# A change to a kernel

A Trainium2 kernel in Tile. Each change is traced through the code before it is run; then its result is given, and at the end why.

## The inputs

From the reference program:

~~~python
D_MODEL = 2048
BATCH = 1
SEQ = 256
DEPTH = 2
HEAD_DIM = 128
N_HEADS_TOTAL = D_MODEL // HEAD_DIM
N_HEADS_C = N_HEADS_TOTAL // 4
N_HEADS_A = (N_HEADS_TOTAL - N_HEADS_C) // 2
N_HEADS_B = N_HEADS_TOTAL - N_HEADS_C - N_HEADS_A
DIFF_QK_DIM = HEAD_DIM // 2
WIDTH_A = N_HEADS_A * HEAD_DIM
WIDTH_B = N_HEADS_B * HEAD_DIM
WIDTH_C = N_HEADS_C * HEAD_DIM
MIX_WIDTH = WIDTH_A + WIDTH_B + WIDTH_C
IN_COLS = 3 * WIDTH_A + 3 * WIDTH_B + 2 * WIDTH_C
DILATION_PATTERNS = ((128, 1), (512, 4), (2048, 16))
BLK = 128
CHUNK = 128
ROPE_THETA = 500000.0
ROPE_FRACTION = 4
FFN_DIM = 5632
CONV_WIDTH = 3
EPS = 1e-6
kernel_name = "hybrid_dilated_diff_sgu_convffn"
_first_inputs = setup_inputs
_narrow_inputs = setup_inputs
~~~

The reference program's inputs, by name, type and shape:

~~~text
x: float32 [1, 256, 2048]
norm_mix: float32 [2, 2048]
w_in: float32 [2, 2048, 5632]
lambda_q1: float32 [2, 64]
lambda_k1: float32 [2, 64]
lambda_q2: float32 [2, 64]
lambda_k2: float32 [2, 64]
diff_subln: float32 [2, 128]
sgu_ln_g: float32 [2, 512]
sgu_ln_b: float32 [2, 512]
sgu_w: float32 [2, 4, 128, 128]
sgu_b: float32 [2, 4, 128]
w_out: float32 [2, 2048, 2048]
norm_ffn: float32 [2, 2048]
w_up: float32 [2, 2048, 11264]
conv_w: float32 [2, 3, 11264]
conv_b: float32 [2, 11264]
w_down: float32 [2, 5632, 2048]
norm_final: float32 [2048]
~~~

## The kernel

This version passes the check below.

~~~python
import math
from collections import defaultdict
from contextlib import ExitStack
import numpy as np
import concourse.bass as bass
import concourse.tile as tile
from concourse import mybir
from concourse._compat import with_exitstack
F32 = mybir.dt.float32
F32R = mybir.dt.float32r
AF = mybir.ActivationFunctionType
ALU = mybir.AluOpType
D = 2048
S = 256
L = 2
NA, NB, NC_ = 6, 6, 4
FFN = 5632
EPS = 1e-6
KT = D // 128
FT = FFN // 128
GROUPS = (16, 16, 12)
NEG = -1.0e30
COL = {"qa": 0, "ka": 768, "va": 1536, "qb": 2304, "kb": 3072, "vb": 3840, "u": 4608, "v": 5120}
UNITS = [
    ("V", "vb", 0, 512), ("V", "vb", 512, 256),
    ("H", "b", 0), ("V", "va", 0, 512),
    ("H", "b", 1), ("V", "va", 512, 256),
    ("H", "b", 2), ("H", "a", 0), ("H", "b", 3), ("V", "v", 0, 512),
    ("H", "b", 4), ("H", "a", 1), ("H", "b", 5),
    ("H", "a", 2), ("H", "a", 3), ("H", "a", 4), ("H", "a", 5),
    ("U", 0), ("U", 1),
]
MIX = [("b", h) for h in range(NB)] + [("a", h) for h in range(NA)] + [("c", h) for h in range(NC_)]
MIX_ROW = {"a": 0, "b": NA * 128, "c": (NA + NB) * 128}
def in_blocks():
    out = []
    for u in UNITS:
        if u[0] == "V":
            c0, n = COL[u[1]] + u[2], u[3]
            kk = 2048 // n
            out += [("V", c0, n, k, kk) for k in range(0, KT, kk)]
        elif u[0] == "H":
            out += [("T", COL["q" + u[1]] + 128 * u[2]), ("T", COL["k" + u[1]] + 128 * u[2])]
        else:
            out += [("T", COL["u"] + 256 * u[1]), ("T", COL["u"] + 256 * u[1] + 128)]
    return out
@with_exitstack
def trunk(ctx, tc, x, w_in, w_out, w_up, w_dn, w_dn3, gains, subln, lam_v, ln, sgu_w, sgu_b, conv, rope, amask, bmask,
          ident_d, out):
    nc = tc.nc
    MM = nc.tensor.matmul
    ACT = nc.scalar.activation
    TT = nc.vector.tensor_tensor
    STT = nc.vector.scalar_tensor_tensor
    PTT = nc.gpsimd.tensor_tensor
    const = ctx.enter_context(tc.tile_pool(name="const", bufs=1))
    lay = ctx.enter_context(tc.tile_pool(name="lay", bufs=1))
    big = ctx.enter_context(tc.tile_pool(name="big", bufs=1))
    wr_p = ctx.enter_context(tc.tile_pool(name="wr", bufs=3))
    wh_p = ctx.enter_context(tc.tile_pool(name="wh", bufs=3))
    wl_p = ctx.enter_context(tc.tile_pool(name="wl", bufs=3))
    tmp = ctx.enter_context(tc.tile_pool(name="tmp", bufs=2))
    vp = ctx.enter_context(tc.tile_pool(name="vp", bufs=1))
    pp = ctx.enter_context(tc.tile_pool(name="pp", bufs=2, space=bass.MemoryType.PSUM))
    sp = ctx.enter_context(tc.tile_pool(name="sp", bufs=2, space=bass.MemoryType.PSUM))
    tp = ctx.enter_context(tc.tile_pool(name="tp", bufs=2, space=bass.MemoryType.PSUM))
    xT = big.tile([128, KT, S], F32, name="xT")
    hH = big.tile([128, KT, S], F32R, name="hH")
    hL = big.tile([128, KT, S], F32R, name="hL")
    gH = big.tile([128, KT, S], F32R, name="gH")
    gL = big.tile([128, KT, S], F32R, name="gL")
    gain_t = const.tile([128, 2 * L + 1, KT], F32, name="gain_t")
    subln_t = const.tile([128, L], F32, name="subln_t")
    nlam = const.tile([128, L], F32, name="nlam")
    am = const.tile([128, 384], F32, name="am")
    bm = const.tile([128, 256], F32, name="bm")
    ident = const.tile([128, 128], F32, name="ident")
    ones = const.tile([128, 128], F32, name="ones")
    eps_t = const.tile([128, 1], F32, name="eps_t")
    kz = [[const.tile([128, S], F32, name=f"kz{i}{j}") for j in range(2)] for i in range(2)]
    accs = {}
    rstd_b = const.tile([128, S], F32, name="rstd_b")
    rstd_t = const.tile([128, 2], F32, name="rstd_t")
    blocks = []
    for l in range(L):
        for i in range(len(in_blocks())):
            blocks.append(w_in[l, i])
        for i in range(16):
            blocks.append(w_out[l, i])
        f0 = 0
        for g, n in enumerate(GROUPS):
            for i in range(2 * f0, 2 * (f0 + n)):
                blocks.append(w_up[l, i])
            for i in range(16):
                blocks.append(w_dn[l, g, i] if n == 16 else w_dn3[l, i])
            f0 += n
    NBLK = len(blocks)
    raw, wH, wL = {}, {}, {}
    def load(i, part=None):
        if i >= NBLK:
            return
        n = blocks[i].shape[-1]
        if i not in raw:
            raw[i] = wr_p.tile([128, 2048], F32, tag="raw", name="raw")
        c = slice(0, n) if part is None else part
        nc.sync.dma_start(out=raw[i][:, c], in_=blocks[i][:, c])
    def split(i, part=None):
        if i >= NBLK:
            return
        n = blocks[i].shape[-1]
        r = raw[i]
        if i not in wH:
            wH[i] = wh_p.tile([128, 2048], F32R, tag="wh", name="wh")
            wL[i] = wl_p.tile([128, 2048], F32R, tag="wl", name="wl")
        c = slice(0, n) if part is None else part
        nc.scalar.copy(wH[i][:, c], r[:, c])
        TT(wL[i][:, c], r[:, c], wH[i].bitcast(F32)[:, c], op=ALU.subtract)
        if c.stop == n:
            raw.pop(i)
            load(i + 3)
    pe_q, ev_q, lo_q, post_q = (defaultdict(list) for _ in range(4))
    cur = [0]
    def boundary():
        b = cur[0]
        for q in (pe_q, ev_q, lo_q):
            for f in q.pop(b, []):
                f()
        split(b + 3)
        for f in post_q.pop(b, []):
            f()
        cur[0] = b + 1
    def three(ps, wh, wl, ah, al, start, stop, flip=False):
        trip = ((wh, ah), (wh, al), (wl, ah))
        for j, (a, b) in enumerate(trip):
            if flip:
                a, b = b, a
            MM(ps, lhsT=a, rhs=b, start=start and j == 0, stop=stop and j == 2)
    def prep1(l_idx, e):
        g = gain_t[:, l_idx, e:e + 1]
        ACT(hH[:, e, :], xT[:, e, :], AF.Copy, scale=g)
        STT(hL[:, e, :], in0=xT[:, e, :], scalar=g, in1=hH.bitcast(F32)[:, e, :], op0=ALU.mult, op1=ALU.subtract)
    def prep(l_idx, d, first, sq=True):
        xs = xT[:, d:d + 2, :]
        for e in (d, d + 1):
            prep1(l_idx, e)
        if sq:
            squares(xs, first)
    def squares(xs, first):
        if first:
            accs[0] = tmp.tile([128, 2, S], F32, tag="e", name="acc")
            ACT(accs[0], xs, AF.Square)
        else:
            sq = tmp.tile([128, 2, S], F32, tag="sh", name="sq")
            ACT(sq, xs, AF.Square)
            PTT(accs[0], accs[0], sq, op=ALU.add)
    def norm_pe(tok):
        ps = tp.tile([128, 512], F32, tag="t", name="nps")
        for j in range(2):
            MM(ps[:, :S], lhsT=ones, rhs=accs[0][:, j, :], start=j == 0, stop=j == 1)
        if tok:
            for t in range(2):
                for j in range(2):
                    MM(ps[:, S + 2 * t:S + 2 * t + 1], lhsT=accs[0][:, j, 128 * t:128 * t + 128], rhs=ones[:, :1],
                       start=j == 0, stop=j == 1)
        return ps
    def norm_post(ps, tok):
        sd = tmp.tile([128, S], F32, tag="qk", name="sd")
        if tok:
            sdt = tmp.tile([128, 2], F32, tag="tiny", bufs=6, name="sdt")
            ACT(sdt, ps[:, S:S + 4:2], AF.Sqrt, scale=1.0 / D, bias=eps_t[:, :1])
            nc.vector.reciprocal(rstd_t, sdt)
        ACT(sd, ps[:, :S], AF.Sqrt, scale=1.0 / D, bias=eps_t[:, :1])
        nc.vector.reciprocal(rstd_b, sd)
    def sched_norm(b, tok, extra=None):
        box = {}
        pe_q[b].append(lambda: box.update(ps=norm_pe(tok)))
        def ev():
            norm_post(box["ps"], tok)
            if extra:
                extra()
        ev_q[b].append(ev)
    P = {}
    def layer_params(l):
        P["ln"] = lay.tile([128, 2, NC_], F32, tag="ln", name="ln_t")
        nc.sync.dma_start(out=P["ln"], in_=ln[l])
        P["wm"] = lay.tile([128, NC_, 128], F32, tag="wm", name="wm")
        nc.sync.dma_start(out=P["wm"], in_=sgu_w[l])
        P["bs"] = lay.tile([128, NC_, 128], F32, tag="bs", name="bs")
        nc.sync.dma_start(out=P["bs"], in_=sgu_b[l].partition_broadcast(128))
        P["conv"] = lay.tile([128, 2 * FT, 4], F32, tag="conv", name="conv_t")
        nc.sync.dma_start(out=P["conv"], in_=conv[l])
        for h in range(NC_):
            nc.gpsimd.affine_select(out=P["wm"][:, h, :], in_=P["wm"][:, h, :], pattern=[[1, 128]],
                                    compare_op=ALU.is_ge, fill=0.0, base=0, channel_multiplier=-1)
    def load_rope():
        P["rope"] = lay.tile([128, 4, S], F32, tag="rope", name="rope_t")
        nc.sync.dma_start(out=P["rope"], in_=rope)
    def scale_rope():
        for j in (2, 3, 0, 1):
            PTT(P["rope"][:, j, :], P["rope"][:, j, :], rstd_b, op=ALU.mult)
    def setup():
        nc.sync.dma_start(out=ident, in_=ident_d)
        nc.sync.dma_start(out=subln_t, in_=subln)
        lv = tmp.tile([128, L, 2, 2, 64], F32, tag="qk", name="lv")
        nc.sync.dma_start(out=lv, in_=lam_v.partition_broadcast(128))
        nc.sync.dma_start(out=am, in_=amask)
        nc.sync.dma_start(out=bm, in_=bmask)
        nc.gpsimd.memset(ones, 1.0)
        nc.gpsimd.memset(eps_t, EPS)
        for i in range(2):
            nc.gpsimd.memset(kz[i][0][64:, :], 0.0)
            nc.gpsimd.memset(kz[i][1][:64, :], 0.0)
        return lv
    def setup_lam(lv):
        pr = tmp.tile([128, L, 2, 64], F32, tag="sh", name="pr")
        TT(pr, lv[:, :, :, 0, :], lv[:, :, :, 1, :], op=ALU.mult)
        dots = tmp.tile([128, L, 2], F32, tag="tiny", bufs=6, name="dots")
        nc.vector.reduce_sum(dots, pr, axis=mybir.AxisListType.X)
        ex = tmp.tile([128, L, 2], F32, tag="tiny", bufs=6, name="ex")
        ACT(ex, dots, AF.Exp)
        for l in range(L):
            li = 0.8 - 0.6 * math.exp(-0.3 * l)
            STT(nlam[:, l:l + 1], in0=ex[:, l, 1:2], scalar=-li, in1=ex[:, l, 0:1], op0=ALU.add, op1=ALU.subtract)
            nc.vector.tensor_scalar(subln_t[:, l:l + 1], subln_t[:, l:l + 1], 1.0 - li, None, op0=ALU.mult)
    vt = {}
    SWAP_A = [(i + 16) % 32 for i in range(32)]
    SWAP_B = [(i + 8) % 16 if i < 16 else i for i in range(32)]
    BATCH = 3
    ob = {}
    ss = {}
    def rope_ev(ps, kind, swap):
        r = P["rope"]
        o = 0 if kind == "a" else 2
        C = r[:, o, :].unsqueeze(1).to_broadcast([128, 2, S])
        Sg = r[:, o + 1, :].unsqueeze(1).to_broadcast([128, 2, S])
        qk = tmp.tile([128, 2, S], F32, tag="qk", name="qk")
        sh = tmp.tile([128, 2, S], F32, tag="sh", name="sh")
        nc.vector.stream_shuffle(sh, ps[:, 0, :], mask=swap)
        PTT(sh, sh, Sg, op=ALU.mult)
        TT(qk, ps[:, 0, :].rearrange("p (a b) -> p a b", a=2), C, op=ALU.mult)
        return qk, sh
    def scores(q, k):
        s = sp.tile([128, 512], F32, tag="s", name="s")
        MM(s[:, 0:128], lhsT=q[:, 0:128], rhs=k[:, 0:128], start=True, stop=True)
        MM(s[:, 128:384], lhsT=q[:, 128:256], rhs=k, start=True, stop=True)
        return s
    SEG = ((0, 128), (128, 384))
    def softmax(ss_, mask, scale, l):
        n = len(ss_)
        e = tmp.tile([128, 2, 384], F32, tag="e", name="e")
        m = tmp.tile([128, 2, 2], F32, tag="tiny", bufs=6, name="m")
        for i, s in enumerate(ss_):
            for t, (a, b) in enumerate(SEG):
                nc.vector.tensor_tensor_reduce(e[:, i, a:b], s[:, a:b], mask[t], scale=1.0, scalar=-3.0e38,
                                               op0=ALU.add, op1=ALU.max, accum_out=m[:, i, t:t + 1])
        nc.vector.tensor_scalar(m[:, :n, :], m[:, :n, :], -scale, None, op0=ALU.mult)
        for i in range(n):
            for t, (a, b) in enumerate(SEG):
                ACT(e[:, i, a:b], e[:, i, a:b], AF.Exp, scale=scale, bias=m[:, i, t:t + 1], accum_out=l[:, i, t:t + 1])
        return e
    def transposes(e):
        ps = tp.tile([128, 512], F32, tag="t", name="pt_ps")
        for j in range(3):
            nc.tensor.transpose(ps[:, 128 * j:128 * j + 128], e[:, 128 * j:128 * j + 128], ident)
        return ps
    def pt_ev(ps):
        pt = tmp.tile([128, 384], F32, tag="pt", name="pt")
        nc.scalar.copy(pt, ps[:, :384])
        return pt
    def put_hi(pos, src):
        nc.scalar.copy(gH[:, pos, :], src)
    def put_lo(pos, src):
        TT(gL[:, pos, :], src, gH.bitcast(F32)[:, pos, :], op=ALU.subtract)
    def head_a(h, b, ps):
        st = {}
        d = 0 if h == NA - 1 else 1
        pos = MIX.index(("a", h))
        sc = 128.0 ** -0.5
        def ev():
            qk, sh = rope_ev(ps, "a", SWAP_A)
            st["qk"], st["sh"] = qk, sh
        ev_q[b].append(ev)
        post_q[b].append(lambda: TT(st["qk"], st["qk"], st["sh"], op=ALU.add))
        b += d
        pe_q[b + 1].append(lambda: st.update(s=scores(st["qk"][:, 0, :], st["qk"][:, 1, :])))
        def soft():
            r = tmp.tile([128, 2, 2], F32, tag="tiny", bufs=6, name="r")
            e = softmax([st["s"]], (am[:, 0:128], am[:, 128:384]), sc, r)
            nc.vector.reciprocal(r[:, 0, :], r[:, 0, :])
            for t, (a, c) in enumerate(SEG):
                ACT(e[:, 0, a:c], e[:, 0, a:c], AF.Copy, scale=r[:, 0, t:t + 1])
            st["e"] = e[:, 0, :]
        post_q[b + 1].append(soft)
        pe_q[b + 3].append(lambda: st.update(t=transposes(st["e"])))
        ev_q[b + 3].append(lambda: st.update(pt=pt_ev(st["t"])))
        def pv():
            o = tp.tile([128, 512], F32, tag="t", name="o_ps")
            v = vt["va"]
            MM(o[:, :256], lhsT=v[:, 0, 128 * h:128 * h + 128], rhs=st["pt"][:, 0:256], start=True, stop=False)
            MM(o[:, 128:256], lhsT=v[:, 1, 128 * h:128 * h + 128], rhs=st["pt"][:, 256:384], start=False, stop=True)
            st["o"] = o
        pe_q[b + 4].append(pv)
        ev_q[b + 4].append(lambda: put_hi(pos, st["o"][:, :S]))
        lo_q[b + 4].append(lambda: put_lo(pos, st["o"][:, :S]))
    def head_b(l, h, b, ps):
        st = {}
        pos = MIX.index(("b", h))
        sc = 64.0 ** -0.5
        def ev():
            st["qk"], st["sh"] = rope_ev(ps, "b", SWAP_B)
        ev_q[b].append(ev)
        def add():
            qk, sh = st["qk"], st["sh"]
            k1, k2 = kz[h % 2]
            TT(qk[:, 0, :], qk[:, 0, :], sh[:, 0, :], op=ALU.add)
            TT(k1[:64, :], qk[:64, 1, :], sh[:64, 1, :], op=ALU.add)
            TT(k2[64:, :], qk[64:, 1, :], sh[64:, 1, :], op=ALU.add)
            st["q"] = qk[:, 0, :]
        post_q[b].append(add)
        b += 1
        pe_q[b + 1].append(lambda: st.update(s=[scores(st["q"], k) for k in kz[h % 2]]))
        def soft():
            j = h % BATCH
            if j == 0:
                ss["t"] = tmp.tile([128, 2 * BATCH], F32, tag="ss", bufs=2, name="ss")
                ss["r"] = tmp.tile([128, 2 * BATCH], F32, tag="ssr", bufs=2, name="ssr")
            st["ss"], st["r"] = ss["t"], ss["r"]
            r = tmp.tile([128, 2, 2], F32, tag="tiny", bufs=6, name="lb")
            e = softmax(st["s"], (bm[:, 128:256], bm), sc, r)
            nc.vector.reciprocal(st["r"][:, 2 * j:2 * j + 2], r[:, 0, :])
            nc.vector.reciprocal(r[:, 1, :], r[:, 1, :])
            STT(r[:, 0, :], in0=r[:, 0, :], scalar=nlam[:, l:l + 1], in1=r[:, 1, :], op0=ALU.mult, op1=ALU.mult)
            for t, (a, c) in enumerate(SEG):
                STT(e[:, 0, a:c], in0=e[:, 1, a:c], scalar=r[:, 0, t:t + 1], in1=e[:, 0, a:c], op0=ALU.mult, op1=ALU.add)
            st["e"] = e[:, 0, :]
        post_q[b + 1].append(soft)
        pe_q[b + 3].append(lambda: st.update(t=transposes(st["e"])))
        ev_q[b + 3].append(lambda: st.update(pt=pt_ev(st["t"])))
        def pv():
            o = tp.tile([128, 512], F32, tag="t", name="ob_ps")
            v, pt = vt["vb"], st["pt"]
            cs = slice(128 * h, 128 * h + 128)
            MM(o[:, 0:128], lhsT=pt[:, 0:128], rhs=v[:, 0, cs], start=True, stop=True)
            MM(o[:, 128:256], lhsT=pt[:, 128:256], rhs=v[:, 0, cs], start=True, stop=False)
            MM(o[:, 128:256], lhsT=pt[:, 256:384], rhs=v[:, 1, cs], start=False, stop=True)
            st["o"] = o
        pe_q[b + 4].append(pv)
        def oev():
            o = tmp.tile([128, 2, 128], F32, tag="ob", bufs=BATCH + 1, name="ob")
            sq = tmp.tile([128, 2, 128], F32, tag="sh", name="sqo")
            for t in range(2):
                i = 2 * (h % BATCH) + t
                ACT(sq[:, t, :], st["o"][:, 128 * t:128 * t + 128], AF.Square, scale=st["r"][:, i:i + 1],
                    accum_out=st["ss"][:, i:i + 1])
            nc.scalar.copy(o, st["o"][:, :256].rearrange("p (a b) -> p a b", a=2))
            ob[h] = o
        ev_q[b + 4].append(oev)
        if h % BATCH == BATCH - 1:
            hs = list(range(h - BATCH + 1, h + 1))
            def rs():
                r = st["ss"]
                ACT(r, r, AF.Sqrt, scale=1.0 / 128, bias=eps_t[:, :1])
                nc.vector.reciprocal(r, r)
                TT(r, r, st["r"], op=ALU.mult)
                for j, g in enumerate(hs):
                    for t in range(2):
                        ACT(ob[g][:, t, :], ob[g][:, t, :], AF.Copy, scale=r[:, 2 * j + t:2 * j + t + 1])
            post_q[b + 4].append(rs)
            for j, g in enumerate(hs):
                def tr(g=g):
                    z = tp.tile([128, 512], F32, tag="t", name="z_ps")
                    for t in range(2):
                        nc.tensor.transpose(z[:, 128 * t:128 * t + 128], ob[g][:, t, :], ident)
                    ob[g] = z
                def zev(g=g):
                    z = ob[g]
                    p = MIX.index(("b", g))
                    ACT(gH[:, p, :], z[:, :S], AF.Copy, scale=subln_t[:, l:l + 1])
                def zpost(g=g):
                    z = ob.pop(g)
                    p = MIX.index(("b", g))
                    STT(gL[:, p, :], in0=z[:, :S], scalar=subln_t[:, l:l + 1], in1=gH.bitcast(F32)[:, p, :], op0=ALU.mult,
                        op1=ALU.subtract)
                pe_q[b + 6 + j].append(tr)
                ev_q[b + 6 + j].append(zev)
                lo_q[b + 6 + j].append(zpost)
    def sgu(b, ps):
        st = {}
        def gel():
            vn = vp.tile([128, 2, 512], F32, tag="vn", name="vn")
            vt["vn"] = vn
            mv = tmp.tile([128, 2, 2], F32, tag="tiny", bufs=6, name="mv")
            for t in range(2):
                ACT(vn[:, t, :], ps[:, t, :], AF.Gelu, scale=rstd_t[:, t:t + 1])
                bs = tmp.tile([128, 6], F32, tag="tiny6", bufs=2, name="bs6")
                nc.vector.bn_stats(bs, vn[:, t, :])
                nc.vector.bn_aggr(mv[:, t, :], bs)
            sd = tmp.tile([128, 2], F32, tag="tiny", bufs=6, name="sdc")
            ACT(sd, mv[:, :, 1], AF.Sqrt, bias=eps_t[:, :1])
            nc.vector.reciprocal(sd, sd)
            for t in range(2):
                nc.vector.tensor_scalar(vn[:, t, :], vn[:, t, :], mv[:, t, 0:1], sd[:, t:t + 1], op0=ALU.subtract,
                                        op1=ALU.mult)
        post_q[b].append(gel)
        def rows():
            rs = tp.tile([128, 512], F32, tag="t", name="rs_ps")
            MM(rs, lhsT=ones, rhs=P["wm"].rearrange("p a b -> p (a b)"), start=True, stop=True)
            st["rs"] = rs
        pe_q[b].append(rows)
        def bias():
            for g in range(NC_):
                STT(P["bs"][:, g, :], in0=st["rs"][:, 128 * g:128 * g + 128], scalar=P["ln"][:, 1, g:g + 1],
                    in1=P["bs"][:, g, :], op0=ALU.mult, op1=ALU.add)
        ev_q[b].append(bias)
        def ymm():
            st["y"] = []
            for j in range(2):
                y = sp.tile([128, 512], F32, tag="s", name="y_ps")
                for g in range(2):
                    for c in range(2):
                        o = 256 * g + 128 * c
                        MM(y[:, o:o + 128], lhsT=vt["vn"][:, c, 128 * (2 * j + g):128 * (2 * j + g) + 128],
                           rhs=P["wm"][:, 2 * j + g, :], start=True, stop=True)
                st["y"].append(y)
        pe_q[b + 3].append(ymm)
        def yev():
            for j in range(2):
                for g in range(2):
                    STT(vt["vn"][:, j, 256 * g:256 * g + 256].rearrange("p (c i) -> p c i", c=2),
                        in0=st["y"][j][:, 256 * g:256 * g + 256].rearrange("p (c i) -> p c i", c=2),
                        scalar=P["ln"][:, 0, 2 * j + g:2 * j + g + 1],
                        in1=P["bs"][:, 2 * j + g, :].unsqueeze(1).to_broadcast([128, 2, 128]), op0=ALU.mult, op1=ALU.add)
        ev_q[b + 3].append(yev)
    def u_unit(j, b, ps):
        def ev():
            u = tmp.tile([128, 2, S], F32, tag="qk", name="u")
            TT(u, ps[:, 0, :].rearrange("p (a b) -> p a b", a=2), rstd_b.unsqueeze(1).to_broadcast([128, 2, S]), op=ALU.mult)
            ACT(u, u, AF.Gelu)
            TT(u, u, vt["vn"][:, j, :].rearrange("p (a b) -> p a b", a=2), op=ALU.mult)
            p = MIX.index(("c", 2 * j))
            nc.scalar.copy(gH[:, p:p + 2, :], u)
            TT(gL[:, p:p + 2, :], u, gH.bitcast(F32)[:, p:p + 2, :], op=ALU.subtract)
        ev_q[b].append(ev)
    def t_unit(act):
        ps = pp.tile([128, 2, 512], F32, tag="p", name="ps")
        for j in range(2):
            b = cur[0]
            wh, wl = wH.pop(b), wL.pop(b)
            for k in range(KT):
                c = slice(128 * k, 128 * k + 128)
                three(ps[:, 0, 256 * j:256 * j + 256], wh[:, c], wl[:, c], hH[:, k, :], hL[:, k, :], k == 0, k == KT - 1)
            if j == 1:
                act(b, ps)
            boundary()
    def v_unit(name, c0, n):
        ps = pp.tile([128, 2, 512], F32, tag="p", name="psv")
        kk = 2048 // n
        for k0 in range(0, KT, kk):
            b = cur[0]
            wh, wl = wH.pop(b), wL.pop(b)
            for k in range(kk):
                c = slice(n * k, n * k + n)
                for t in range(2):
                    ts = slice(128 * t, 128 * t + 128)
                    three(ps[:, t, :n], wh[:, c], wl[:, c], hH[:, k0 + k, ts], hL[:, k0 + k, ts], k0 + k == 0,
                          k0 + k == KT - 1, flip=True)
            if k0 + kk == KT:
                if name == "v":
                    sgu(b, ps)
                else:
                    def ev():
                        if c0 == 0:
                            vt[name] = vp.tile([128, 2, 768], F32, tag=name, name=name)
                        for t in range(2):
                            ACT(vt[name][:, t, c0:c0 + n], ps[:, t, :n], AF.Copy, scale=rstd_t[:, t:t + 1])
                    ev_q[b].append(ev)
            boundary()
    def down(nk, after):
        for d in range(0, KT, 2):
            ps = pp.tile([128, 2, 512], F32, tag="p", name="psd")
            for kh in range(2):
                b = cur[0]
                wh, wl = wH.pop(b), wL.pop(b)
                n = nk // 2
                for k in range(n):
                    kk = kh * n + k
                    for j in range(2):
                        c = slice(128 * (2 * k + j), 128 * (2 * k + j) + 128)
                        three(ps[:, j, :S], wh[:, c], wl[:, c], gH[:, kk, :], gL[:, kk, :], kk == 0, kk == nk - 1)
                if kh == 1:
                    def ev(d=d, ps=ps):
                        TT(xT[:, d:d + 2, :], xT[:, d:d + 2, :], ps[:, :, :S], op=ALU.add)
                        if after:
                            after(d)
                    ev_q[b].append(ev)
                boundary()
    def ffn_pair(l, f, slot):
        def act(b, ps):
            st = {}
            def ev():
                up = tmp.tile([128, 2, S], F32, tag="qk", name="up")
                TT(up, ps[:, 0, :].rearrange("p (a b) -> p a b", a=2), rstd_b.unsqueeze(1).to_broadcast([128, 2, S]),
                   op=ALU.mult)
                st["up"] = up
            def rest():
                cv, up = P["conv"], st["up"]
                c = tmp.tile([128, 2, S], F32, tag="sh", name="c")
                for j in range(2):
                    q = 2 * f + j
                    ACT(c[:, j, :], up[:, j, :], AF.Identity, scale=cv[:, q, 2:3], bias=cv[:, q, 3:4])
                for j in range(2):
                    q = 2 * f + j
                    STT(c[:, j, 1:], in0=up[:, j, :S - 1], scalar=cv[:, q, 1:2], in1=c[:, j, 1:], op0=ALU.mult, op1=ALU.add)
                    STT(c[:, j, 2:], in0=up[:, j, :S - 2], scalar=cv[:, q, 0:1], in1=c[:, j, 2:], op0=ALU.mult, op1=ALU.add)
                ACT(c[:, 0, :], c[:, 0, :], AF.Silu)
                TT(c[:, 0, :], c[:, 0, :], c[:, 1, :], op=ALU.mult)
                put_hi(slot, c[:, 0, :])
                put_lo(slot, c[:, 0, :])
            ev_q[b].append(ev)
            post_q[b].append(rest)
        t_unit(act)
    with tc.manual_schedule():
        def ldx(d, n=2):
            nc.sync.dma_start(out=xT[:, d:d + n, :], in_=x[:, d:d + n, :])
        ch = [slice(512 * q, 512 * q + 512) for q in range(4)]
        ldx(0, 1)
        nc.sync.dma_start(out=gain_t, in_=gains)
        load(0, ch[0])
        ldx(1, 1)
        load(0, ch[1])
        ldx(2)
        load(0, ch[2])
        load(0, ch[3])
        ldx(4)
        load(1)
        ldx(6)
        ldx(8)
        ldx(10)
        load(2)
        ldx(12)
        ldx(14)
        for q in range(4):
            prep1(0, q)
            split(0, ch[q])
        load_rope()
        def sq(*ds):
            for d in ds:
                squares(xT[:, d:d + 2, :], d == 0)
        prep(0, 4, False, sq=False)
        sq(0, 2)
        split(1)
        for d in (6, 8, 10):
            prep(0, d, False, sq=False)
        sq(4, 6)
        split(2)
        for d in (12, 14):
            prep(0, d, False, sq=False)
        sq(8, 10)
        lv = setup()
        post_q[0].append(lambda: sq(12, 14))
        post_q[4].append(lambda: layer_params(0))
        post_q[4].append(lambda: setup_lam(lv))
        sched_norm(3, True, scale_rope)
        for l in range(L):
            for u in UNITS:
                if u[0] == "V":
                    v_unit(u[1], u[2], u[3])
                elif u[0] == "H":
                    if u[1] == "a":
                        t_unit(lambda b, ps: head_a(u[2], b, ps))
                    else:
                        t_unit(lambda b, ps: head_b(l, u[2], b, ps))
                else:
                    t_unit(lambda b, ps: u_unit(u[1], b, ps))
            down(KT, lambda d: prep(2 * l + 1, d, d == 0))
            sched_norm(cur[0], False)
            f = 0
            for g, n in enumerate(GROUPS):
                for i in range(n):
                    ffn_pair(l, f, i)
                    f += 1
                if g == 1 and l + 1 < L:
                    pass
                last = g == len(GROUPS) - 1
                if not last:
                    down(n, None)
                elif l + 1 < L:
                    layer_params(l + 1)
                    load_rope()
                    down(n, lambda d: prep(2 * l + 2, d, d == 0))
                    sched_norm(cur[0], True, scale_rope)
                else:
                    def fin(d):
                        squares(xT[:, d:d + 2, :], d == 0)
                        for e in (d, d + 1):
                            ACT(xT[:, e, :], xT[:, e, :], AF.Copy, scale=gain_t[:, 2 * L, e:e + 1])
                    down(n, fin)
        ps = norm_pe(False)
        norm_post(ps, False)
        for d in range(0, KT, 2):
            eng = nc.gpsimd if d % 6 == 4 else nc.vector
            eng.tensor_tensor(xT[:, d:d + 2, :], xT[:, d:d + 2, :], rstd_b.unsqueeze(1).to_broadcast([128, 2, S]),
                              op=ALU.mult)
            nc.sync.dma_start(out=out[:, d:d + 2, :], in_=xT[:, d:d + 2, :])
def _rope(dim):
    rot = dim // 4
    inv = (1.0 / (np.float32(500000.0) ** (np.arange(0, rot, 2, dtype=np.float32) / np.float32(rot)))).astype(np.float32)
    ang = np.arange(S, dtype=np.float32)[:, None] * inv[None, :]
    return np.cos(ang).astype(np.float32).T, np.sin(ang).astype(np.float32).T
def _constants():
    rope = np.zeros((128, 4, S), np.float32)
    rope[:, 0] = 1.0
    rope[:, 2] = 1.0
    c, s = _rope(128)
    rope[0:16, 0], rope[16:32, 0] = c, c
    rope[0:16, 1], rope[16:32, 1] = -s, s
    c, s = _rope(64)
    for o in (0, 64):
        rope[o:o + 8, 2], rope[o + 8:o + 16, 2] = c, c
        rope[o:o + 8, 3], rope[o + 8:o + 16, 3] = -s, s
    i, j = np.arange(S)[:, None], np.arange(S)[None, :]
    causal = i >= j
    n = (causal & (i - j <= 128)).astype(np.int64) + (causal & ((i - j) % 4 == 0)) + (causal & ((i - j) % 16 == 0))
    fa = np.where(n > 0, np.log(np.maximum(n, 1)) * math.sqrt(128.0), NEG).astype(np.float32)
    fb = np.where(causal, 0.0, NEG).astype(np.float32)
    pack = lambda m: np.ascontiguousarray(np.concatenate([m[:128, :128], m[128:, :]], axis=1))
    return rope, pack(fa), np.ascontiguousarray(fb[128:]), np.eye(128, dtype=np.float32)
def _layout(a):
    x = np.ascontiguousarray(a["x"].reshape(S, KT, 128).transpose(2, 1, 0))
    w = a["w_in"].reshape(L, KT, 128, -1)
    blk = []
    for b in in_blocks():
        if b[0] == "T":
            blk.append(w[:, :, :, b[1]:b[1] + 128].transpose(0, 2, 1, 3).reshape(L, 128, 2048))
        else:
            _, c0, n, k, kk = b
            blk.append(w[:, k:k + kk, :, c0:c0 + n].transpose(0, 2, 1, 3).reshape(L, 128, 2048))
    w_in = np.ascontiguousarray(np.stack(blk, axis=1))
    def pairs(rows, nk):
        m = rows.reshape(nk, 128, KT // 2, 2, 128).reshape(2, nk // 2, 128, KT // 2, 2, 128)
        return m.transpose(3, 0, 2, 1, 4, 5).reshape(KT, 128, -1)
    order = np.concatenate([MIX_ROW[t] + 128 * h + np.arange(128) for t, h in MIX])
    w_out = np.ascontiguousarray(np.stack([pairs(a["w_out"][l][order], KT) for l in range(L)]))
    up = a["w_up"].reshape(L, KT, 128, 2, FT, 128)
    w_up = np.ascontiguousarray(up.transpose(0, 4, 3, 2, 1, 5).reshape(L, 2 * FT, 128, 2048))
    dn = a["w_down"]
    w_dn = np.ascontiguousarray(np.stack([np.stack([pairs(dn[l][2048 * g:2048 * g + 2048], 16) for g in range(2)])
                                          for l in range(L)]))
    w_dn3 = np.ascontiguousarray(np.stack([pairs(dn[l][4096:], 12) for l in range(L)]))
    gains = np.stack([a["norm_mix"][0], a["norm_ffn"][0], a["norm_mix"][1], a["norm_ffn"][1], a["norm_final"]])
    gains = np.ascontiguousarray(gains.reshape(2 * L + 1, KT, 128).transpose(2, 0, 1))
    subln = np.ascontiguousarray(a["diff_subln"].T)
    lam = np.ascontiguousarray(np.stack([np.stack([a["lambda_q1"], a["lambda_k1"]], 1),
                                         np.stack([a["lambda_q2"], a["lambda_k2"]], 1)], 1))
    ln = np.ascontiguousarray(np.stack([a["sgu_ln_g"], a["sgu_ln_b"]], 1).reshape(L, 2, NC_, 128).transpose(0, 3, 1, 2))
    sgu_w = np.ascontiguousarray(a["sgu_w"].transpose(0, 3, 1, 2))
    cw = np.concatenate([a["conv_w"], a["conv_b"][:, None]], axis=1).reshape(L, 4, 2, FT, 128)
    conv = np.ascontiguousarray(cw.transpose(0, 4, 3, 2, 1).reshape(L, 128, 2 * FT, 4))
    rope, am, bm, ident = _constants()
    return [x, w_in, w_out, w_up, w_dn, w_dn3, gains, subln, lam, ln, sgu_w, np.ascontiguousarray(a["sgu_b"]), conv, rope,
            am, bm, ident]
_NAMES = ["x", "w_in", "w_out", "w_up", "w_dn", "w_dn3", "gains", "subln", "lam", "ln", "sgu_w", "sgu_b", "conv", "rope",
          "amask", "bmask", "ident"]
def kernel(**inputs):
    import concourse.bacc as _bacc
    import concourse.tile as _tile
    from concourse.bass_utils import run_bass_kernel_spmd as _run
    vals = _layout({k: np.asarray(v) for k, v in inputs.items()})
    nc = _bacc.Bacc("TRN2", target_bir_lowering=False, num_devices=1)
    arrays, args = {}, []
    for name, v in zip(_NAMES, vals):
        arrays[f"in_{name}"] = v
        args.append(nc.dram_tensor(f"in_{name}", v.shape, mybir.dt.from_np(v.dtype), kind="ExternalInput").ap())
    args.append(nc.dram_tensor("out_0", (128, KT, S), F32, kind="ExternalOutput").ap())
    with _tile.TileContext(nc) as tc:
        trunk(tc, *args)
    r = _run(nc, [arrays], core_ids=[0])
    return np.ascontiguousarray(r.results[0]["out_0"].transpose(2, 1, 0).reshape(1, S, D))
~~~

## The check

Each version is built for the chip and then run in the instruction-level simulator with its race detector on. The run must end, and the outputs must be finite and agree with the reference within bounds. A version can fail by a data race, a semaphore race, a deadlock, NaN or inf, wrong values, a read of memory that it has not written, or a refusal by the build. The simulator fills memory that was never written with NaN and refuses most reads of bytes that still belong to an earlier tile. Tile gives a tile its slot at its first write; tiles of one tag take their slots in the order in which the code first writes them, while other ready work may be reordered; a deadlock over slots is found when the kernel is built. The race detector takes semaphore waits and drains, with what follows from them, as order. Queue order serves between TensorE's matmuls and transposes, except in the row-tile case below; on another engine it does not order a compute instruction's write after an earlier compute instruction's read, whatever the distance. It also counts as data races, when nothing orders them, two engines on one PSUM bank and 32-partition quadrant, reads included; two matmuls from different row tiles of one tiling mode into one bank and quadrant; and two Pool instructions in which different Q7 cores both read or both write the same 16 partitions, the cores being counted from each operand's start partition. A wait on an engine's compute instruction covers its earlier compute instructions. Most reads of SBUF or PSUM bytes last written under another tensor's name are refused, padding included.

## Change 1, to the kernel above

~~~diff
--- before.py
+++ after.py
@@ -25,10 +25,9 @@
     ("V", "vb", 0, 512), ("V", "vb", 512, 256),
     ("H", "b", 0), ("V", "va", 0, 512),
     ("H", "b", 1), ("V", "va", 512, 256),
-    ("H", "b", 2), ("H", "a", 0), ("H", "b", 3), ("V", "v", 0, 512),
-    ("H", "b", 4), ("H", "a", 1), ("H", "b", 5),
-    ("H", "a", 2), ("H", "a", 3), ("H", "a", 4), ("H", "a", 5),
-    ("U", 0), ("U", 1),
+    ("H", "b", 2), ("H", "a", 0), ("H", "b", 3), ("H", "a", 1), ("H", "b", 4), ("H", "a", 2), ("H", "b", 5),
+    ("H", "a", 3), ("H", "a", 4), ("H", "a", 5),
+    ("V", "v", 0, 512), ("U", 0), ("U", 1),
 ]
 MIX = [("b", h) for h in range(NB)] + [("a", h) for h in range(NA)] + [("c", h) for h in range(NC_)]
 MIX_ROW = {"a": 0, "b": NA * 128, "c": (NA + NB) * 128}
@@ -273,7 +272,6 @@
         TT(gL[:, pos, :], src, gH.bitcast(F32)[:, pos, :], op=ALU.subtract)
     def head_a(h, b, ps):
         st = {}
-        d = 0 if h == NA - 1 else 1
         pos = MIX.index(("a", h))
         sc = 128.0 ** -0.5
         def ev():
@@ -281,7 +279,7 @@
             st["qk"], st["sh"] = qk, sh
         ev_q[b].append(ev)
         post_q[b].append(lambda: TT(st["qk"], st["qk"], st["sh"], op=ALU.add))
-        b += d
+        b += 1
         pe_q[b + 1].append(lambda: st.update(s=scores(st["qk"][:, 0, :], st["qk"][:, 1, :])))
         def soft():
             r = tmp.tile([128, 2, 2], F32, tag="tiny", bufs=6, name="r")
@@ -384,8 +382,18 @@
                 pe_q[b + 6 + j].append(tr)
                 ev_q[b + 6 + j].append(zev)
                 lo_q[b + 6 + j].append(zpost)
-    def sgu(b, ps):
-        st = {}
+    def sgu_bias(b, st):
+        def rows():
+            rs = tp.tile([128, 512], F32, tag="t", name="rs_ps")
+            MM(rs, lhsT=ones, rhs=P["wm"].rearrange("p a b -> p (a b)"), start=True, stop=True)
+            st["rs"] = rs
+        pe_q[b].append(rows)
+        def bias():
+            for g in range(NC_):
+                STT(P["bs"][:, g, :], in0=st["rs"][:, 128 * g:128 * g + 128], scalar=P["ln"][:, 1, g:g + 1],
+                    in1=P["bs"][:, g, :], op0=ALU.mult, op1=ALU.add)
+        ev_q[b].append(bias)
+    def sgu(b, ps, st):
         def gel():
             vn = vp.tile([128, 2, 512], F32, tag="vn", name="vn")
             vt["vn"] = vn
@@ -402,16 +410,6 @@
                 nc.vector.tensor_scalar(vn[:, t, :], vn[:, t, :], mv[:, t, 0:1], sd[:, t:t + 1], op0=ALU.subtract,
                                         op1=ALU.mult)
         post_q[b].append(gel)
-        def rows():
-            rs = tp.tile([128, 512], F32, tag="t", name="rs_ps")
-            MM(rs, lhsT=ones, rhs=P["wm"].rearrange("p a b -> p (a b)"), start=True, stop=True)
-            st["rs"] = rs
-        pe_q[b].append(rows)
-        def bias():
-            for g in range(NC_):
-                STT(P["bs"][:, g, :], in0=st["rs"][:, 128 * g:128 * g + 128], scalar=P["ln"][:, 1, g:g + 1],
-                    in1=P["bs"][:, g, :], op0=ALU.mult, op1=ALU.add)
-        ev_q[b].append(bias)
         def ymm():
             st["y"] = []
             for j in range(2):
@@ -422,7 +420,7 @@
                         MM(y[:, o:o + 128], lhsT=vt["vn"][:, c, 128 * (2 * j + g):128 * (2 * j + g) + 128],
                            rhs=P["wm"][:, 2 * j + g, :], start=True, stop=True)
                 st["y"].append(y)
-        pe_q[b + 3].append(ymm)
+        pe_q[b + 2].append(ymm)
         def yev():
             for j in range(2):
                 for g in range(2):
@@ -430,7 +428,7 @@
                         in0=st["y"][j][:, 256 * g:256 * g + 256].rearrange("p (c i) -> p c i", c=2),
                         scalar=P["ln"][:, 0, 2 * j + g:2 * j + g + 1],
                         in1=P["bs"][:, 2 * j + g, :].unsqueeze(1).to_broadcast([128, 2, 128]), op0=ALU.mult, op1=ALU.add)
-        ev_q[b + 3].append(yev)
+        ev_q[b + 2].append(yev)
     def u_unit(j, b, ps):
         def ev():
             u = tmp.tile([128, 2, S], F32, tag="qk", name="u")
@@ -455,6 +453,9 @@
     def v_unit(name, c0, n):
         ps = pp.tile([128, 2, 512], F32, tag="p", name="psv")
         kk = 2048 // n
+        st = {}
+        if name == "v":
+            sgu_bias(cur[0], st)
         for k0 in range(0, KT, kk):
             b = cur[0]
             wh, wl = wH.pop(b), wL.pop(b)
@@ -466,7 +467,7 @@
                           k0 + k == KT - 1, flip=True)
             if k0 + kk == KT:
                 if name == "v":
-                    sgu(b, ps)
+                    sgu(b, ps, st)
                 else:
                     def ev():
                         if c0 == 0:
~~~

### Trace

1. The hunks, in order.
 - `UNITS`: `("V","v",0,512)` moves from before head b4 to after head a5. The a and b heads now alternate as b2 a0 b3 a1 b4 a2 b5 a3 a4 a5. `in_blocks()` and hence `_layout` follow.
 - `head_a`: `d` goes, and every a head uses `b += 1`. This touches the queue keys of tags `s`, `t`, `pt`, and of gH/gL.
 - `sgu_bias`: `rows` (one PSUM tile of tag `t`) and `bias` (P["bs"]) become a separate function.
 - `sgu`: it takes `st`, and `ymm`/`yev` move from b+3 to b+2 (tag `s`, vn).
 - `v_unit`: it makes `st`, and for "v" calls `sgu_bias(cur[0], st)` at the unit's first block.

2. Block numbers within a layer: vb 0-5, b0 6-7, va 8-11, b1 12-13, va 14-15, b2 16-17, a0 18-19, b3 20-21, a1 22-23, b4 24-25, a2 26-27, b5 28-29, a3 30-31, a4 32-33, a5 34-35, v 36-39, U0 40-41, U1 42-43. That is 44 blocks, equal to IN_COLS/128 = 5632/128. Kernel and host both read `in_blocks()`, so weights and columns agree.

3. Do values exist before use? Head b0 (second block 7) runs `pv` at 12, after vb is evacuated at 3 and 5. Head a0 (second block 19) runs `pv` at 24, after va ends at 15. Head a5 (35) has scores at 37, transposes at 39, `pv` and `put_hi`/`put_lo` at 40, and `down` begins at 44. Dropping `d` is therefore harmless: the last a head no longer sits directly before the U units.

4. Is vn ready for the U units? `gel` is in `post_q[39]`, `ymm` in `pe_q[41]`, `yev` in `ev_q[41]`. U0 appends its `ev` to `ev_q[41]` when block 41 is traced, after `yev` was appended at 39. The list therefore runs `yev` first, then `TT(u, u, vt["vn"][:, j, :]...)`. `ymm` makes both y tiles before `yev` overwrites vn. The two `s` slots were last used by a5's scores at 37, read by `soft` in post 37. U1 reads at 43 and fills gH 14-15 before `down`. This closes.

5. Is P["bs"] right? `rows` and `bias` run at 36 and `yev` reads at 41. P["wm"] and P["ln"] come from `layer_params` at post 4, or before the last `down` of the previous layer. `st` is one dictionary shared by `sgu_bias` and `sgu`, so `st["rs"]` and `st["y"]` coexist. In value terms this closes.

6. Tag `t` has two slots (`tp`, bufs=2). Its users by block, from 21 to 43:
 - b2 (17): transposes 21, pv 22, z tiles 24, 25, 26.
 - a0 (19): 23, 24. b3 (21): 25, 26. a1 (23): 27, 28. b4 (25): 29, 30. a2 (27): 31, 32.
 - b5 (29): transposes 33, pv 34, z tiles 36, 37, 38.
 - a3 (31): 35, 36. a4 (33): 37, 38. a5 (35): 39, 40.
 - `rows`: 36.
 Blocks 24, 25, 26, 37, 38 hold two each. Block 36 holds three: z of b3, `o_ps` of a3, and `rs_ps`.

7. Order within `pe_q[36]`: `tr` appended at 29, a3's `pv` at 31, `rows` at 36. So z and o take both slots, and the first write of `rs_ps`, `MM(rs, lhsT=ones, ...)`, must wait until one of them is released. Who reads them last?
 - z: `zev` (ScalarE, `ev_q[36]`), then `zpost`, an `STT` on VectorE in `lo_q[36]`.
 - o: `put_hi` (ScalarE, `ev_q[36]`), then `put_lo`, a `TT` on VectorE in `lo_q[36]`.
 Each slot's release needs a VectorE instruction from `lo_q[36]`.

8. What stands before those on VectorE? `boundary()` walks `for q in (pe_q, ev_q, lo_q)`. `ev_q[36]` holds `zev`, `put_hi` and `bias`. `bias` is four `STT` on VectorE with `in0=st["rs"]`. VectorE's code order at 36 is thus bias ×4, `zpost`, `put_lo`. The Trainium skill's PSUM page calls the VectorE queue strict FIFO. If the stream keeps code order, a cycle stands: `rs` matmul waits for a slot, the slot waits for `zpost` or `put_lo`, these wait behind `bias`, and `bias` waits for the `rs` matmul.

9. A triple of this tag already existed before the change, and has to be compared. In the old order b2's second block was 17, b3's 21, and v ran 22-25, so block 25 held z (b1), `pt_ps` (b3's transposes) and `rs_ps`. There `pt_ps` has one reader, `nc.scalar.copy(pt, ps[:, :384])` on ScalarE in `ev_q[25]`. Its slot comes free without VectorE, so `rs` could proceed and `bias` followed. At the new block 36 the second tile is a `pv` output instead, whose last reader is on VectorE after `bias`. The old triple had an exit which the new one lacks.

10. Could reordering open the cycle? `zpost` and `put_lo` do not depend on `bias`, so a scheduler free to move ready VectorE work could run them first. The body stands under `tc.manual_schedule()`, and the code sorts its work by hand into `pe_q`, `ev_q`, `lo_q` and `post_q`, which points to streams kept as written. What that context does internally is not printed, so this stays the one uncertainty.

11. Remaining tags. `qk`: a head's tile is read by scores two blocks later, before the next head's `ev` in the same boundary; two slots serve. `e`: written in post b+2, read by transposes in pe b+4, alternating. `ob` has four slots; b3's `ob` at ev 26 follows the last first-batch transposes in pe 26. `vn` has one slot, released at U1 before the next layer. No SBUF size changes, and no operand is new in kind.

12. Weighing. Data flow, indices and the earlier `ymm` all close. The one fault is at block 36 of each layer: three tiles of tag `t` on two slots, both holders needing VectorE work written after the `bias` that needs the third. With code order kept per engine this is a certain cycle, met at build. The forecast is a deadlock, with a pass possible only if VectorE work is reordered there.

Verdict before the run: it deadlocks (chance of passing: 21 in 100).

### Result

The version deadlocked.

~~~text
DeadlockException: Deadlock detected!
Tile rs_ps_2527 (needed by I-2528, InstMatmult from kernel.py::388) is waiting for a slot of tag 't' of pool 'tp' (bufs=2); all of that tag's slots are held by o_ps_2524, z_ps_2521.
Tile raw_2541 (needed by I-2542, InstDMACopy from kernel.py::105) is waiting for a slot of tag 'raw' (without tag= or offset=, a tile's tag is its name) of pool 'wr' (bufs=3); all of that tag's slots are held by raw_2329, raw_2405, raw_2482.
If the tiles on a line above must be live at the same time, raise bufs= for their tag or give some of them another tag.
  line 676, in kernel: with _tile.TileContext(nc) as tc:
~~~

## Trying a fix

Steps 6 to 8 found this: `rs_ps_2527` waits on tag `t`, held by `z_ps_2521` and `o_ps_2524`, whose VectorE readers stand behind `bias`. A repair must give `rows` a block with a free slot. Block 39 has only a5's transposes, still before `yev` at 41.

~~~diff
--- before.py
+++ after.py
@@ -456,5 +456,5 @@
         st = {}
         if name == "v":
-            sgu_bias(cur[0], st)
+            sgu_bias(cur[0] + 3, st)
         for k0 in range(0, KT, kk):
             b = cur[0]
~~~

At block 36 only z and o remain. Block 39 then holds `pt_ps` and `rs_ps`; their slots come from block 38, whose `zpost` and `put_lo` precede `bias` on VectorE. Block 40 adds a5's `o_ps`, after the `pt` copy has released its slot. `bias` still precedes `yev` by two blocks. No tile is added. The risk is a second fault that the early deadlock hid, perhaps in layer 2, but the other tags' counts close. Chance of passing: 90 in 100.

The patched version passed the check.

The pass confirms that `rows` and `bias` fit at block 39; it was not run on a chip. The patch cures the fault, adding no order beyond need. It gives up the early start, returning both to the unit's last block. "A repair must give `rows` a block with a free slot" is false: by the code's order, `ev_q[b].append(bias)` could instead become `lo_q[b].append(bias)`, behind `zpost` and `put_lo`; no run tested that.

## Why change 1 failed

The rule: where all slots of a tag are held, at least one of them must come free without passing behind an instruction that needs the waiting tile, on an engine that keeps its written order. It follows from the two-slot pool `tp` and from VectorE keeping its written order.

On a chip. The build stops while the instructions are being ordered, so no program exists and nothing reaches a chip.

The trace in hindsight. Steps 6 to 8 decided it, and step 9 rightly explained why the old triple passed.

Step 4 is false where it says "The two `s` slots were last used by a5's scores at 37". Each a head writes one `s` tile, so one slot was a5's at 37 and the other a4's at 35. Both are read by `soft` in their own post, well before 41, so the closing stands.

Step 10 left open what `manual_schedule` does. The result settles it for this case: the VectorE work was not reordered so as to free a slot. The patched version passed, so no second fault showed.

To carry over. When a block of work moves to another boundary of a hand-ordered schedule, count the tiles of each tag first written there or still held from before. Where they exceed `bufs`, check that some holder's last reader is not queued behind an instruction that needs the waiting tile.
